# A change to a kernel

A Trainium2 kernel in raw Bass. Each change is traced through the code before it is run; then its result is given, and at the end why.

## The inputs

From the reference program:

~~~python
D_MODEL = 1024
BATCH = 1
SEQ = 256
DEPTH = 2
DEC_BATCH = 8
DEC_SEQ = 8
PAST_LEN = 2048
PAGE_SIZE = 128
D_MIX = D_MODEL
D_A = D_MIX // 2
N_A = 64
H_A = D_A // N_A
D_B = D_MIX - D_A
H_B = 4
DK_B = D_B // H_B
R_W = 64
R_A = 64
R_G = 128
RWKV_COLS = 3 * D_A + R_W + R_A + R_G
MLSTM_COLS = 4 * D_B + 2 * H_B
IN_COLS = RWKV_COLS + MLSTM_COLS
RWKV_SPLITS = [D_A, 2 * D_A, 3 * D_A, 3 * D_A + R_W, 3 * D_A + R_W + R_A]
MLSTM_SPLITS = [2 * D_B, 3 * D_B, 4 * D_B, 4 * D_B + H_B]
CONV_W = 4
CHUNK = 64
D_FF = 2816
ALPHA = (2.0 * DEPTH) ** 0.25
BETA = (8.0 * DEPTH) ** -0.25
LN_EPS = 1e-5
GN_EPS = 64e-5
MH_EPS = 1e-6
kernel_name = 'hymba_rwkv7_mlstm_macaron_deepnorm_step'
~~~

The reference program's inputs, by name, type and shape:

~~~text
x_prompt: float32 [1, 256, 1024]
x_sample: float32 [8, 8, 1024]
state_shift: float32 [2, 8, 1792]
state_wkv: float32 [2, 8, 8, 64, 64]
state_conv: float32 [2, 8, 3, 1024]
state_C: float32 [2, 8, 4, 128, 128]
state_n: float32 [2, 8, 4, 128]
state_m: float32 [2, 8, 4]
ffn1_wg: float32 [2, 1024, 2816]
ffn1_wu: float32 [2, 1024, 2816]
ffn1_wd: float32 [2, 2816, 1024]
ln1_g: float32 [2, 1024]
ln1_b: float32 [2, 1024]
w_in: float32 [2, 1024, 3848]
mu_shift: float32 [2, 1792]
w0: float32 [2, 512]
w2: float32 [2, 64, 512]
a0: float32 [2, 512]
a2: float32 [2, 64, 512]
g2: float32 [2, 128, 512]
k_k: float32 [2, 512]
k_a: float32 [2, 512]
r_k: float32 [2, 8, 64]
gn_g: float32 [2, 512]
gn_b: float32 [2, 512]
conv_w: float32 [2, 4, 1024]
conv_b: float32 [2, 1024]
i_bias: float32 [2, 4]
f_bias: float32 [2, 4]
mh_g: float32 [2, 512]
w_out: float32 [2, 1024, 1024]
ln2_g: float32 [2, 1024]
ln2_b: float32 [2, 1024]
ffn2_wg: float32 [2, 1024, 2816]
ffn2_wu: float32 [2, 1024, 2816]
ffn2_wd: float32 [2, 2816, 1024]
ln3_g: float32 [2, 1024]
ln3_b: float32 [2, 1024]
~~~

## The kernel

This version passes the check below. Parts that the changes do not touch are left out, as marked.

~~~python
import math
from contextlib import ExitStack
import concourse.bass as bass
from concourse import mybir
ALU = mybir.AluOpType
ACT = mybir.ActivationFunctionType
F32 = mybir.dt.float32
F32R = mybir.dt.float32r
AX_X = mybir.AxisListType.X
P = 128
NEG = -1e30
E_HALF = math.exp(-0.5)
class Signal:
    def __init__(self, sem, n, head=0):
        self.sem, self.n, self.head = sem, n, head
    def by(self, L, k):
        return L * self.n + (self.head + k)
def hymba_kernel(nc, I, O):
    DEPTH, DM, FF = I["ffn1_wg"].shape
    TP = I["x_prompt"].shape[1]
    SB, ST, _ = I["x_sample"].shape
    TS = SB * ST
    T = TP + TS
    HA, NA = I["state_wkv"].shape[2:4]
    HB, DK = I["state_C"].shape[2:4]
    CW = I["conv_w"].shape[1]
    DA, DB = HA * NA, HB * DK
    RW = I["w2"].shape[1]
    ALPHA = (2.0 * DEPTH) ** 0.25
    LN_EPS, GN_EPS, MH_EPS = 1e-5, 64e-5, 1e-6
    KSCALE = DK ** -0.5
    KT = DM // P
    NFF = FF // P
    CH = 64
# ... lines 35 to 37 left out
    NRW = 3 * NJ + 2
    NQK = 2 * DB // P
    NIN = NQK + 2 * HB + NRW
    TV, TO, TR = NQK, NQK + HB, NQK + 2 * HB
    RCOLS = I["mu_shift"].shape[1]
    GCOL = RCOLS + 4 * DB
    LEAD = CW - 1
    SEG = LEAD + ST
    S0C = LEAD + TP
    W = S0C + SB * SEG
    NTT = 3
    TT = [(0, P), (P, P), (2 * P, TS)]
    assert T == 320 and TP == 2 * P and NA == CH == TS and 2 * NA == P == DK and RW == CH and KT == 8 and ST == 8
    RS = 4
    NUP, NDN = 2 * NFF, NFF // 2
    FFN = NUP + 2 * NDN
    up4 = lambda n: -(-n // RS) * RS
    U1 = 0
    WI = up4(FFN)
    WO = WI + up4(NIN)
# ... lines 58 to 64 left out
    LOOK = 3
    assert NUP % RS == 0 and NDN == 2 * RS + 3 and NIN == 7 * RS + 2
    with ExitStack() as ctx:
        def sb(name, shape, dt=F32):
            return ctx.enter_context(nc.sbuf_tensor(name, shape, dt))
        def signal(name, n, head=0):
            return Signal(ctx.enter_context(nc.semaphore(name)), n, head)
# ... lines 72 to 78 left out
        spare = sb("spare", [P, 2 * KT * T])
        z = sb("z", [P, KT, T])
        ident = sb("ident", [P, P])
# ... lines 82 to 86 left out
        bmask = sb("bmask", [P, SB])
# ... lines 88 to 91 left out
        gbias = sb("gbias", [HB, 4])
# ... lines 93 to 108 left out
        def area(at, *dims, rows=P, of=scratch):
            n = math.prod(dims)
            assert at + n <= of.shape[1], (at, dims)
            v = of[0:rows, at:at + n]
            if len(dims) == 1:
                return v
            names = " ".join(f"d{i}" for i in range(len(dims)))
            return v.rearrange(f"p ({names}) -> p {names}", **{f"d{i}": d for i, d in enumerate(dims)})
# ... lines 117 to 122 left out
        vrow2 = area(OPEN + P, P)
        hist_shift = area(16000, RCOLS, rows=SB)
# ... lines 125 to 130 stand in the diff
        A1 = A0 + (NQK + HB) * T
        row = area(A1, 12, T, rows=HB)
        lim = area(A1 + 12 * T, 32, rows=HB)
        A2 = A1 + 12 * T + 32
        va = area(A2, NTT, HB, DK + 1)
        kt = area(A2 + NTT * HB * (DK + 1), NTT, HB, DK)
        A3 = A2 + NTT * HB * (2 * DK + 1)
# ... lines 138 to 162 stand in the diff
        rm = area(10752, NRW, T)
# ... lines 164 to 170 stand in the diff
        uv = area(19072, NCH, NJ, 2, CH)
# ... lines 172 to 194 left out
        bank = [ctx.enter_context(nc.psum_tensor(f"bank{i}", [P, 512], F32)) for i in range(8)]
# ... lines 196 to 222 left out
        hist_ready = signal("hist_ready", 1)
        leads_zero = signal("leads_zero", 1)
        proj_ready = signal("proj_ready", NIN, RS)
        conv_ready = signal("conv_ready", NQK)
        qk_ready = signal("qk_ready", 1)
        og_ready = signal("og_ready", 1)
        gatew_in = signal("gatew_in", 64)
        gates_mm = signal("gates_mm", 1)
        m_in = signal("m_in", 16)
        absf_ready = signal("absf_ready", 1)
        lnf_ready = signal("lnf_ready", 1)
# ... lines 234 to 243 stand in the diff
        kv_ready = signal("kv_ready", NTT)
# ... lines 245 to 248 left out
        wlog_ready = signal("wlog_ready", NTT)
# ... lines 250 to 263 stand in the diff
        c0_decayed = signal("c0_decayed", 1)
        cs_mm = signal("cs_mm", 2 * HB)
        cs_ready = signal("cs_ready", 2 * HB)
# ... lines 267 to 336 left out
        def carry(pool):
            pool.tensor_tensor(mark[:, :], ones[0:1, 0:1], ones[0:1, 0:1], ALU.mult)
            pool.drain()
        def seqs(ap):
            s = ap.shape
            names = " ".join(f"q{i}" for i in range(len(s) - 1))
            return ap.rearrange(f"{names} (b t) -> {names} b t", t=ST)
# ... lines 344 to 348 left out
        def bcast(ap, dim, n):
            sh = list(ap.shape)
            sh[dim] = n
            return ap.broadcast_to(sh)
# ... lines 353 to 372 left out
        def tile_views(n):
            at, rows = TT[n]
            return at, rows, 0 if n < 2 else 1
        def v_tokens(h, n):
            if n < 2:
                return proj[:, TV + h, LEAD + n * P:LEAD + (n + 1) * P]
            return vs[:, h, :]
        def turn(pe, out, src):
            rows = src.shape[0]
# ... lines 382 to 425 stand in the diff
                    pe.wait_ge(tile_w.sem, tile_w.by(L, n))
# ... lines 427 to 432 left out
                for h in range(HB):
                    last = pe.matmul(bank[2][0:rows, h * rows:(h + 1) * rows], qk[:, HB + h, at:at + rows],
                                     qk[:, h, at:at + rows], start=True, stop=True)
# ... lines 436 to 458 stand in the diff
                        if h == 0:
                            pe.wait_ge(caug_ready.sem, caug_ready.by(L, 1))
                        last = pe.matmul(out, qh[:, h, at:at + rows], Caug[:, h, :], start=False, stop=True)
# ... lines 462 to 491 stand in the diff
            turn(pe, bank[5][0:HB + SB * HB, 0:P], nout[:, :]).then_inc(nout_turned.sem, 1)
            pe.wait_ge(cs_ready.sem, cs_ready.by(L, 2 * HB))
# ... lines 494 to 497 left out
            pe.wait_ge(yb_ready.sem, yb_ready.by(L, NTT))
# ... lines 499 to 640 left out
        def samples_memory_in(pe, L):
# ... lines 642 to 656 left out
                                         start=True, stop=True)
# ... lines 658 to 691 stand in the diff
            act.wait_ge(cols_turned.sem, cols_turned.by(L, 1))
            for n in range(NTT):
                rows = TT[n][1]
                src = bank[7][0:rows, n * 4 * HB:(n + 1) * 4 * HB].rearrange("p (q h) -> p q h", q=4)
# ... lines 696 to 701 stand in the diff
                act.wait_ge(tile_mm.sem, tile_mm.by(L, n + 1))
                if n == 2:
                    act.wait_ge(caug_ready.sem, caug_ready.by(L, 2))
                elif n:
                    act.wait_ge(tile_w.sem, tile_w.by(L, n))
# ... lines 707 to 725 stand in the diff
            act.activation(rm[:, 3 * NJ + 1, :], rm[:, 3 * NJ + 1, :], ACT.Sigmoid)
# ... lines 727 to 782 left out
            act.activation(gnst[:, 1, :], gnst[:, 1, :], ACT.Sqrt).then_inc(gsd_ready.sem, 1)
            act.wait_ge(pw_turned.sem, pw_turned.by(L, 1))
            act.activation(pwkv_out[:, :, :, :].rearrange("p j q k -> p (j q k)"), bank[4][0:NA, :],
                           ACT.Copy).then_inc(sw_ready.sem, 1)
            for b in range(SB):
                act.wait_ge(sw_turned.sem, sw_turned.by(L, b + 1))
                act.activation(wkv_out[:, b, :, :, :].rearrange("p j q k -> p (j q k)"), bank[5 + b % 3][0:NA, :],
                               ACT.Copy).then_inc(sw_ready.sem, 1)
# ... lines 791 to 806 stand in the diff
            dve.wait_ge(lnf_ready.sem, lnf_ready.by(L, 1))
# ... lines 808 to 832 left out
            for at in (0, P):
# ... lines 834 to 839 stand in the diff
                rows = TT[n][1]
                ts(cols[0:rows, n, 3, :], cols[0:rows, n, 3, :], KSCALE, None, ALU.mult)
            dve.drain()
            for n in range(NTT):
                rows = TT[n][1]
# ... lines 845 to 850 stand in the diff
                if n:
# ... lines 852 to 858 left out
                if n:
# ... lines 860 to 880 stand in the diff
                        add = bank[5 + h // 2][:, (h % 2) * (DK + 1):(h % 2 + 1) * (DK + 1)]
                        if n == 0:
                            last = dve.tensor_copy(Caug[:, h, :], add)
                        else:
# ... lines 885 to 928 stand in the diff
            nb = nout[:, HB:HB + SB * HB].rearrange("p (b h) -> p b h", b=SB)
            dec = rexp[:, :, :].rearrange("p h t -> p (h t)")[:, 0:HB * TS].rearrange(
# ... lines 931 to 937 stand in the diff
            tt(seqs(rm[:, :, TP:T]), hist(cur)[:, :, :, LEAD - 1:SEG - 1], hist(cur)[:, :, :, LEAD:SEG],
# ... lines 939 to 1174 left out
        def start_layer(pool, L):
            at = 0
            lay = lambda w: w[bass.ds(L, 1)]
            for name, n in (("mu_shift", NRW), ("w0", NJ), ("a0", NJ), ("k_k", NJ), ("k_a", NJ), ("r_k", NJ),
# ... lines 1179 to 1184 left out
                else:
                    src = w.rearrange("l (n p) -> (l n) p", p=P)
# ... lines 1187 to 1196 left out
        def pool_mixers(pool, L):
            lay = lambda w: w[bass.ds(L, 1)]
            dma = pool.dma_start
# ... lines 1200 to 1206 left out
            for q, at in enumerate((0, 32)):
                src = lay(I["w_in"])[:, :, GCOL + q * HB:GCOL + (q + 1) * HB].rearrange(
                    "l (k p) n -> p (l k) n", p=P)
                dma(gatew[:, :, at:at + HB], src).then_inc(gatew_in.sem, 16)
            for q, name in enumerate(("i_bias", "f_bias")):
                dma(gbias[:, q:q + 1], lay(I[name]).rearrange("l h -> h l")).then_inc(gatew_in.sem, 16)
            dma(w2p[0:RW, :], lay(I["w2"]).rearrange("l r n -> (l r) n")).then_inc(lora_in.sem, 16)
            dma(a2p[P - RW:P, :], lay(I["a2"]).rearrange("l r n -> (l r) n")).then_inc(lora_in.sem, 16)
            dma(g2s[:, :], lay(I["g2"]).rearrange("l r n -> (l r) n")).then_inc(lora_in.sem, 16)
            pool.wait_ge(hist_ready.sem, hist_ready.by(L, 1))
# ... lines 1217 to 1251 stand in the diff
                last = pool.tensor_tensor(C0[:, b, :, :], C0[:, b, :, :], bcast(dec[:, b, :, :], 2, DK), ALU.mult)
            last.then_inc(c0_decayed.sem, 1)
            pool.wait_ge(cs_ready.sem, cs_ready.by(L, 2 * HB))
            pool.wait_ge(nrow_ready.sem, nrow_ready.by(L, 1))
            carry(pool)
            dma(lay(O["s_C"]).rearrange("l b h d e -> d (l b h) e"),
                C0[:, :, :, :].rearrange("d b h e -> d (b h) e")).then_inc(c_out.sem, 16)
# ... lines 1259 to 1295 left out
        def each(eng, first, count, body):
            turns = (count - (steps_of[first + count - 1] > 1)) // RS
            if turns > 1:
                with eng.Fori(0, turns) as i:
                    for u in range(RS):
                        body(first + u, i)
            else:
                for u in range(RS * turns):
                    body(first + u, 0)
            for u in range(RS * turns, count):
                body(first + u, 0)
# ... lines 1307 to 1349 left out
        def _(pe):
# ... lines 1351 to 1357 left out
            with pe.Fori(0, DEPTH) as L:
# ... lines 1359 to 1430 left out
                def in_tile(p, i):
                    pe.wait_ge(proj_ready.sem, proj_ready.by(L, RS * i + (p - WI) - RS + 1))
                    chunk_of_columns(p, i, bank[(p - WI) % RS][:, 0:T])
# ... lines 1434 to 1440 stand in the diff
                    if p - WO >= 4:
                        pe.wait_ge(z_ready.sem, z_ready.by(L, KT + p - WO - 3))
# ... lines 1443 to 1453 left out
        def _(act):
# ... lines 1455 to 1457 left out
            with act.Fori(0, DEPTH) as L:
                def split_hi(p, i=0):
                    act.wait_ge(raw_in[p % RS].sem, raw_in[p % RS].by(L, 16 * (i + loads_before[p] + 1)))
                    act.wait_ge(used.sem, used.by(L, RS * i + max(0, p - RS + 1)))
                    act.activation(whi[:, p % RS, :], raw[:, p % RS, :], ACT.Copy).then_inc(
                        hi_ready.sem, steps_of[p])
# ... lines 1464 to 1507 left out
                def in_tile(p, i):
                    act.wait_ge(used.sem, used.by(L, RS * i + p + 1))
                    n = RS * i + (p - WI)
                    for dst, src in ((slice(LEAD, LEAD + TP), bank[(p - WI) % RS][:, 0:TP]),
                                     (None, bank[(p - WI) % RS][:, TP:T])):
                        if isinstance(i, int):
                            tile = proj[:, n:n + 1, :]
                        else:
                            tile = proj[:, bass.ds(n, 1), :]
                        if dst:
                            act.activation(tile[:, :, dst].rearrange("p k t -> p (k t)"), src, ACT.Copy)
                        else:
                            out = tile[:, :, S0C:W].rearrange("p k (b t) -> p (k b) t", t=SEG)[:, :, LEAD:SEG]
# ... lines 1521 to 1534 stand in the diff
                    squares(p - WO, p - WO + 1, 1)
                layer_norm(1)
                ffn(U2, 1, 2, [])
            for n, (_, rows) in enumerate(TT):
                act.wait_ge(end_turned.sem, 2 * n + 2)
                act.activation(xrows[0:rows, n, 4 * P:8 * P], bank[2 * n + 1][0:rows, :], ACT.Copy).then_inc(
                    end_high.sem, 1)
        @block.vector
        def _(dve):
# ... lines 1544 to 1553 left out
            with dve.Fori(0, DEPTH) as L:
                def split_lo(p, i=0):
                    dve.wait_ge(hi_ready.sem, hi_ready.by(L, RS * i + p + 1))
                    dve.tensor_tensor(wlo[:, p % RS, :], raw[:, p % RS, :], whi[:, p % RS, :].bitcast(F32),
                                      ALU.subtract).then_inc(lo_ready.sem, steps_of[p])
# ... lines 1559 to 1618 left out
                each(dve, WI + LOOK, NQK, split_lo)
# ... lines 1620 to 1628 stand in the diff
                    residual(p - WO, p - WO + 1, 1, 1.0 / ALPHA, (p - WO) % 4, lambda o: WO + o + 1)
# ... lines 1630 to 1635 left out
        def _(pool):
            make_constants(pool)
            pool.wait_ge(x_turned.sem, KT)
            with pool.Fori(0, DEPTH) as L:
                start_layer(pool, L)
                def hidden_lo(f):
                    def one(k, i):
                        pair = f * NFF + k + 2 * i
                        pool.wait_ge(up_done.sem, up_done.by(L, pair + 1))
                        at = lambda t: (t[:, bass.ds(k + 2 * i, 1), :].rearrange("p k t -> p (k t)"))
# ... lines 1646 to 1688 left out
~~~

## The check

Each version is built for the chip and then run in the instruction-level simulator with its race detector on. The run must end, and the outputs must be finite and agree with the reference within bounds. A version can fail by a data race, a semaphore race, a deadlock, NaN or inf, wrong values, a read of memory that it has not written, or a refusal by the build. The simulator fills memory that was never written with NaN and refuses most reads of bytes that still belong to an earlier tile. The race detector takes semaphore waits and drains, with what follows from them, as order. Queue order serves between TensorE's matmuls and transposes, except in the row-tile case below; on another engine it does not order a compute instruction's write after an earlier compute instruction's read, whatever the distance. It also counts as data races, when nothing orders them, two engines on one PSUM bank and 32-partition quadrant, reads included; two matmuls from different row tiles of one tiling mode into one bank and quadrant; and two Pool instructions in which different Q7 cores both read or both write the same 16 partitions, the cores being counted from each operand's start partition. A wait on an engine's compute instruction covers its earlier compute instructions. Most reads of SBUF or PSUM bytes last written under another tensor's name are refused, padding included.

## Change 1, to the kernel above

~~~diff
--- before.py
+++ after.py
@@ -125,6 +125,7 @@
         hist_conv = area(16000 + RCOLS, 2 * DB, rows=SB * LEAD)
         xrows = area(OPEN, NTT, DM)
         proj = area(0, NIN, W)
+        zflat = z[:, :, :].rearrange("p a b -> p (a b)")
         A0 = NIN * W
         qk = area(A0, NQK, T)
         og = area(A0 + NQK * T, HB, T)
@@ -138,25 +139,28 @@
         qh = area(A3, HB, T)
         ends = area(A3 + 1280, NQK, SB + 1, LEAD)
         vs = area(A3 + 1280 + NQK * (SB + 1) * LEAD, HB, TS)
-        num = area(A3 + 1280, HB, DK + 1)
-        hc = area(A3 + 1796, HB, DK)
-        hsq = area(A3 + 2308, HB, DK)
-        wexp = area(A3 + 2820, HB, P)
-        rexp = area(A3 + 3332, HB, P)
-        Caug = area(A3 + 3844, HB, DK + 1)
-        cols = area(A3 + 4360, NTT, 4, HB)
-        small = area(A3 + 4408, 64)
-        n0 = area(A3 + 4472, SB, HB)
-        nout = area(A3 + 4504, HB + SB * HB)
-        nrow = area(A3 + 4540, DK, rows=HB + SB * HB)
-        gatew = area(A3 + 4668, KT, CH)
-        yb_new = area(A3 + 4668 + KT * CH, HB, T)
-        tail = area(0, 2 * DB + RCOLS, rows=LEAD * (SB + 1), of=spare)
+        num = area(A3 + 1280, NTT, HB, DK + 1)
+        wexp = area(A3 + 2828, HB, P)
+        rexp = area(A3 + 3340, HB, P)
+        Caug = area(A3 + 3852, HB, DK + 1)
+        cols = area(A3 + 4368, NTT, 4, HB)
+        small = area(A3 + 4416, 96)
+        n0 = area(A3 + 4512, SB, HB)
+        nout = area(A3 + 4544, HB + SB * HB)
+        nrow = area(A3 + 4580, DK, rows=HB + SB * HB)
+        A4 = A3 + 4580 + DK
+        gatew = area(A4, KT, CH)
+        ctail = area(A4 + KT * CH, 2 * DB, rows=LEAD * (SB + 1))
+        yb_new = area(A4 + KT * CH, HB, T)
+        tail = area(0, RCOLS, rows=SB + 1, of=spare)
         C0 = area(0, SB, HB, DK, of=spare)
         yb = area((KT + NJ) * T, HB, T, of=spare)
         vmask = area(0, SB, HB, DK, rows=TS)
-        inter = area(4200, HB, TS)
-        assert TO * W <= 4200
+        QM = SB * (TS + ST)
+        qm = [area(TO * W, QM), area(TO * W + QM, QM), area(SB * HB * DK, QM, of=spare), zflat[:, 3 * DA:3 * DA + QM]]
+        hc = area(A0, NTT, HB, DK)
+        hsq = area(A1, NTT, HB, DK)
+        assert SB * HB * DK <= TO * W and TO * W + 2 * QM <= TR * W
         ar = area(0, NJ, NCH, 2, 2, CH)
         zv = area(5552, NJ, NCH, 2, CH)
         bk = area(8112, NJ, NCH, 2, CH)
@@ -164,7 +168,6 @@
         C1 = 15232
         lw, cum, aa, kk, e1, e2, kn, gg = (area(C1 + i * NJ * T, NJ, T) for i in range(8))
         bkh = area(25472, NJ, NCH, 2, CH)
-        zflat = z[:, :, :].rearrange("p a b -> p (a b)")
         w2p, a2p, g2s = (zflat[:, i * DA:(i + 1) * DA] for i in range(3))
         scores = area(10752, NCH, NJ, 2, 2, CH)
         bkt = area(16512, NCH, NJ, 2, CH)
@@ -234,10 +237,14 @@
         rows_ready = signal("rows_ready", 1)
         m_out = signal("m_out", 32)
         ends_ready = signal("ends_ready", 1)
+        ends_turned = signal("ends_turned", 1)
+        ends_out = signal("ends_out", 1)
+        ends_left = signal("ends_left", 32)
         tail_turned = signal("tail_turned", 1)
         tail_ready = signal("tail_ready", 1)
-        tail_out = signal("tail_out", 64)
-        c0_in = signal("c0_in", 32)
+        tail_out = signal("tail_out", 32)
+        c0_in = signal("c0_in", 16)
+        n0_in = signal("n0_in", 16)
         n0_turned = signal("n0_turned", 1)
         n0_ready = signal("n0_ready", 1)
         kv_turned = signal("kv_turned", NTT)
@@ -250,14 +257,16 @@
         wexp_ready = signal("wexp_ready", NTT)
         tile_w = signal("tile_w", NTT)
         inter_mm = signal("inter_mm", 1)
-        inter_ready = signal("inter_ready", 1)
+        inter_read = signal("inter_read", 1)
+        qm_zero = signal("qm_zero", 1)
+        c0_read = signal("c0_read", 1)
         num_mm = signal("num_mm", NTT)
         num_ready = signal("num_ready", NTT)
         cadd_mm = signal("cadd_mm", 2)
         caug_ready = signal("caug_ready", 2)
-        hvar_ready = signal("hvar_ready", NTT)
-        hsd_ready = signal("hsd_ready", NTT)
-        h_ready = signal("h_ready", NTT)
+        hvar_ready = signal("hvar_ready", 1)
+        hsd_ready = signal("hsd_ready", 1)
+        h_ready = signal("h_ready", 1)
         h_turned = signal("h_turned", NTT)
         yb_ready = signal("yb_ready", NTT)
         vmask_ready = signal("vmask_ready", 1)
@@ -382,44 +391,48 @@
             if tuple(src.shape) == (P, P):
                 return pe.transpose(out, src, ident[:, :])
             return pe.matmul(out, src, ident[0:rows, 0:rows], start=True, stop=True)
-        def tensor_mixers(pe, L):
+        def gates_product(pe, L):
             pe.wait_ge(gatew_in.sem, gatew_in.by(L, 64))
-            pe.wait_ge(proj_ready.sem, proj_ready.by(L, NIN))
+            pe.wait_ge(hist_ready.sem, hist_ready.by(L, 1))
             for k in range(KT):
-                last = pe.matmul(bank[3][0:CH, 0:T], gatew[:, k, :], x[:, k, :], start=(k == 0), stop=(k == KT - 1))
+                last = pe.matmul(bank[6][0:CH, 0:T], gatew[:, k, :], x[:, k, :], start=(k == 0), stop=(k == KT - 1))
             last.then_inc(gates_mm.sem, 1)
+        def conv_ends_turned(pe, L):
             pe.wait_ge(ends_ready.sem, ends_ready.by(L, 1))
             for n in range(NQK):
-                pe.transpose(bank[n // 4][0:LEAD * (SB + 1), (n % 4) * P:(n % 4 + 1) * P],
-                             ends[:, n, :, :].rearrange("p s j -> p (s j)"), ident[:, :])
-            for n in range(NRW):
-                b = 4 + n // 4
-                src = proj[:, TR + n, S0C - SEG:W].rearrange("p (s t) -> p s t", t=SEG)[:, :, SEG - 1]
-                last = pe.transpose(bank[b][0:SB + 1, (n % 4) * P:(n % 4 + 1) * P], src, ident[:, :])
-            last.then_inc(tail_turned.sem, 1)
-            pe.wait_ge(tail_ready.sem, tail_ready.by(L, 1))
-            pe.wait_ge(qk_ready.sem, qk_ready.by(L, 1))
-            for n in range(NTT):
-                at, rows, _ = tile_views(n)
-                if n >= 1:
-                    pe.wait_ge(kv_ready.sem, kv_ready.by(L, n))
-                for h in range(HB):
-                    turn(pe, bank[4][0:rows, h * DK:(h + 1) * DK], qk[:, HB + h, at:at + rows])
-                for h in range(HB):
-                    last = pe.transpose(bank[5][0:rows, h * DK:(h + 1) * DK], v_tokens(h, n), ident[:, :])
-                last.then_inc(kv_turned.sem, 1)
-            pe.wait_ge(c0_in.sem, c0_in.by(L, 32))
-            turn(pe, bank[6][:, 0:SB * HB], nrow[0:SB * HB, :]).then_inc(
-                n0_turned.sem, 1)
+                last = pe.transpose(bank[4 + n // 4][0:LEAD * (SB + 1), (n % 4) * P:(n % 4 + 1) * P],
+                                    ends[:, n, :, :].rearrange("p s j -> p (s j)"), ident[:, :])
+            last.then_inc(ends_turned.sem, 1)
+        def keys_values_turned(pe, L, n):
+            at, rows, _ = tile_views(n)
+            if n == 0:
+                pe.wait_ge(ends_out.sem, ends_out.by(L, 1))
+                pe.wait_ge(qk_ready.sem, qk_ready.by(L, 1))
+            else:
+                pe.wait_ge(kv_ready.sem, kv_ready.by(L, n))
+            for h in range(HB):
+                turn(pe, bank[4][0:rows, h * DK:(h + 1) * DK], qk[:, HB + h, at:at + rows])
+            for h in range(HB):
+                last = pe.transpose(bank[5][0:rows, h * DK:(h + 1) * DK], v_tokens(h, n), ident[:, :])
+            last.then_inc(kv_turned.sem, 1)
+        def gate_columns(pe, L):
             pe.wait_ge(rows_ready.sem, rows_ready.by(L, 1))
+            pe.wait_ge(n0_in.sem, n0_in.by(L, 16))
+            turn(pe, bank[6][:, 0:SB * HB], nrow[0:SB * HB, :]).then_inc(n0_turned.sem, 1)
             for n in range(NTT):
                 at, rows, _ = tile_views(n)
                 for q, r in enumerate((5, 9, 10, 11)):
                     last = turn(pe, bank[7][0:rows, (n * 4 + q) * HB:(n * 4 + q + 1) * HB], row[:, r, at:at + rows])
             last.then_inc(cols_turned.sem, 1)
+        CS_BANKS = (0, 1, 2, 3, 6, 0, 1, 2)
+        def tensor_mixers(pe, L):
+            pe.wait_ge(proj_ready.sem, proj_ready.by(L, NIN))
             pe.wait_ge(n0_ready.sem, n0_ready.by(L, 1))
             pe.wait_ge(cols_ready.sem, cols_ready.by(L, 1))
-            pe.wait_ge(kv_ready.sem, kv_ready.by(L, NTT))
+            for n in range(NRW):
+                src = proj[:, TR + n, S0C - SEG:W].rearrange("p (s t) -> p s t", t=SEG)[:, :, SEG - 1]
+                last = pe.transpose(bank[4 + n // 4][0:SB + 1, (n % 4) * P:(n % 4 + 1) * P], src, ident[:, :])
+            last.then_inc(tail_turned.sem, 1)
             for n in range(NTT):
                 at, rows, _ = tile_views(n)
                 if n:
@@ -436,23 +449,25 @@
                 last.then_inc(tile_mm.sem, 1)
                 pe.wait_ge(tile_w.sem, tile_w.by(L, n + 1))
                 if n == 2:
-                    pe.wait_ge(h_ready.sem, h_ready.by(L, 2))
-                    for h in range(HB):
-                        for b in range(SB):
-                            last = pe.matmul(bank[7][:, h * TS + b * ST:h * TS + (b + 1) * ST], C0[:, b, h, :],
-                                             qh[:, h, TP + b * ST:TP + (b + 1) * ST], start=True, stop=True)
+                    pe.wait_ge(caug_ready.sem, caug_ready.by(L, 2))
                     for h in range(HB):
                         last = pe.matmul(bank[6][0:TS, h * SB:(h + 1) * SB], qh[:, h, TP:T], n0[:, :, h],
                                          start=True, stop=True)
                     last.then_inc(inter_mm.sem, 1)
-                    pe.wait_ge(inter_ready.sem, inter_ready.by(L, 1))
-                if n:
+                if n == 0:
+                    pe.wait_ge(tail_ready.sem, tail_ready.by(L, 1))
+                else:
                     pe.wait_ge(num_ready.sem, num_ready.by(L, n))
                 for h in range(HB):
                     out = bank[3 + h // 2][0:rows, (h % 2) * (DK + 1):(h % 2 + 1) * (DK + 1)]
                     if n == 2:
-                        pe.matmul(out[:, 0:DK], inter[:, h, :], ident[:, :], start=True, stop=False,
-                                  skip_group_check=True)
+                        if h == 0:
+                            pe.wait_ge(c0_in.sem, c0_in.by(L, 16))
+                        for b in range(SB):
+                            last = pe.matmul(out[:, 0:DK], qm[h][:, b * TS:(b + 1) * TS], C0[:, b, h, :],
+                                             start=(b == 0), stop=False, skip_group_check=True)
+                        if h == HB - 1:
+                            last.then_inc(c0_read.sem, 1)
                     last = pe.matmul(out, wexp[0:rows, h, 0:rows], va[0:rows, n, h, :], start=(n < 2),
                                      stop=(n != 1), skip_group_check=(n == 2))
                     if n == 1:
@@ -462,30 +477,30 @@
                 last.then_inc(num_mm.sem, 1)
                 if n < 2:
                     pe.wait_ge(kw_ready.sem, kw_ready.by(L, 1))
-                    if n == 1:
-                        pe.wait_ge(caug_ready.sem, caug_ready.by(L, 1))
                     for h in range(HB):
                         out = bank[5 + h // 2][:, (h % 2) * (DK + 1):(h % 2 + 1) * (DK + 1)]
                         last = pe.matmul(out, kt[0:rows, n, h, :], va[0:rows, n, h, :], start=True, stop=True)
                     last.then_inc(cadd_mm.sem, 1)
-                pe.wait_ge(h_ready.sem, h_ready.by(L, n + 1))
-                if n:
-                    pe.wait_ge(yb_ready.sem, yb_ready.by(L, n))
-                for h in range(HB):
-                    last = turn(pe, bank[7][:, h * rows:(h + 1) * rows], hc[0:rows, h, :])
-                last.then_inc(h_turned.sem, 1)
             pe.wait_ge(vmask_ready.sem, vmask_ready.by(L, 1))
-            pe.wait_ge(caug_ready.sem, caug_ready.by(L, 2))
+            pe.wait_ge(num_ready.sem, num_ready.by(L, NTT))
+            for i, b in enumerate(CS_BANKS):
+                if i == 4:
+                    pe.wait_ge(inter_read.sem, inter_read.by(L, 1))
+                if i == 5:
+                    pe.wait_ge(h_ready.sem, h_ready.by(L, 1))
+                    for n in range(NTT):
+                        rows = TT[n][1]
+                        for h in range(HB):
+                            last = turn(pe, bank[(7, 4, 5)[n]][:, h * rows:(h + 1) * rows], hc[0:rows, n, h, :])
+                        last.then_inc(h_turned.sem, 1)
+                if i >= 5:
+                    pe.wait_ge(cs_ready.sem, cs_ready.by(L, i - 4))
+                last = pe.matmul(bank[b][:, :], kt[0:TS, 2, i // 2, :],
+                                 vmask[:, 4 * (i % 2):4 * (i % 2) + 4, i // 2, :], start=True, stop=True)
+                last.then_inc(cs_mm.sem, 1)
+            pe.wait_ge(cs_ready.sem, cs_ready.by(L, 4))
             for h in range(HB):
-                for half in range(2):
-                    i = 2 * h + half
-                    if i >= 4:
-                        pe.wait_ge(cs_ready.sem, cs_ready.by(L, i - 3))
-                    last = pe.matmul(bank[i % 4][:, :], kt[0:TS, 2, h, :],
-                                     vmask[:, 4 * half:4 * half + 4, h, :], start=True, stop=True)
-                    last.then_inc(cs_mm.sem, 1)
-            for h in range(HB):
-                last = pe.matmul(bank[6][:, h * SB:(h + 1) * SB], kt[0:TS, 2, h, :], bmask[0:TS, :],
+                last = pe.matmul(bank[3][:, h * SB:(h + 1) * SB], kt[0:TS, 2, h, :], bmask[0:TS, :],
                                  start=True, stop=True)
             last.then_inc(ns_mm.sem, 1)
             pe.wait_ge(nout_ready.sem, nout_ready.by(L, 1))
@@ -658,34 +673,32 @@
             last.then_inc(s0_mm.sem, 1)
             pe.wait_ge(s0sum_ready.sem, s0sum_ready.by(L, 1))
         LEVELS = [(lv, c) for lv in range(6) for c in range(NCH) if lv < NLV[c]]
-        def scalar_mixers(act, L):
+        def copy_ends(act, L):
             act.activation(ends[:, :, :, :], proj[:, 0:NQK, S0C - SEG:W].rearrange(
                 "p n (s t) -> p n s t", t=SEG)[:, :, :, SEG - LEAD:SEG], ACT.Copy)
             act.activation(seqs(vs[:, :, :]), hist(proj[:, TV:TO, :])[:, :, :, LEAD:SEG],
                            ACT.Copy).then_inc(ends_ready.sem, 1)
+        def output_gate(act, L):
             act.activation(og[:, :, 0:TP], proj[:, TO:TR, LEAD:LEAD + TP], ACT.Sigmoid)
             act.activation(seqs(og[:, :, TP:T]), hist(proj[:, TO:TR, :])[:, :, :, LEAD:SEG],
                            ACT.Sigmoid).then_inc(og_ready.sem, 1)
-            act.wait_ge(conv_ready.sem, conv_ready.by(L, NQK))
-            act.activation(qk[:, :, :], qk[:, :, :], ACT.Silu).then_inc(qk_ready.sem, 1)
-            act.wait_ge(tail_turned.sem, tail_turned.by(L, 1))
-            for i in range(2):
-                act.activation(tail[:, i * 512:(i + 1) * 512], bank[i][0:LEAD * (SB + 1), :], ACT.Copy)
-            for i in range(4):
-                n = min(512, RCOLS - i * 512)
-                last = act.activation(tail[0:SB + 1, 2 * DB + i * 512:2 * DB + i * 512 + n],
-                                      bank[4 + i][0:SB + 1, 0:n], ACT.Copy)
-            last.then_inc(tail_ready.sem, 1)
+        def log_forget(act, L):
             act.wait_ge(absf_ready.sem, absf_ready.by(L, 1))
             act.activation(row[:, 2, :], row[:, 2, :], ACT.Exp, scale=-1.0)
             act.drain()
             act.activation(row[:, 2, :], row[:, 2, :], ACT.Ln, bias=ones[0:HB, 0:1]).then_inc(lnf_ready.sem, 1)
-            for n in range(NTT):
-                at, rows, _ = tile_views(n)
-                act.wait_ge(kv_turned.sem, kv_turned.by(L, n + 1))
-                act.activation(kt[0:rows, n, :, :], bank[4][0:rows, :].rearrange("p (h d) -> p h d", h=HB), ACT.Copy)
-                act.activation(va[0:rows, n, :, 0:DK], bank[5][0:rows, :].rearrange("p (h d) -> p h d", h=HB),
-                               ACT.Copy).then_inc(kv_ready.sem, 1)
+        def copy_ends_out(act, L):
+            act.wait_ge(ends_turned.sem, ends_turned.by(L, 1))
+            for i in range(2):
+                last = act.activation(ctail[:, i * 512:(i + 1) * 512], bank[4 + i][0:LEAD * (SB + 1), :], ACT.Copy)
+            last.then_inc(ends_out.sem, 1)
+        def copy_keys_values(act, L, n):
+            rows = TT[n][1]
+            act.wait_ge(kv_turned.sem, kv_turned.by(L, n + 1))
+            act.activation(kt[0:rows, n, :, :], bank[4][0:rows, :].rearrange("p (h d) -> p h d", h=HB), ACT.Copy)
+            act.activation(va[0:rows, n, :, 0:DK], bank[5][0:rows, :].rearrange("p (h d) -> p h d", h=HB),
+                           ACT.Copy).then_inc(kv_ready.sem, 1)
+        def copy_gate_columns(act, L):
             act.wait_ge(n0_turned.sem, n0_turned.by(L, 1))
             act.activation(n0[:, :, :], bank[6][:, 0:SB * HB].rearrange("p (b h) -> p b h", b=SB),
                            ACT.Copy).then_inc(n0_ready.sem, 1)
@@ -696,6 +709,12 @@
                 act.activation(cols[0:rows, n, 0, :], src[:, 0, :], ACT.Copy)
                 last = act.activation(cols[0:rows, n, 1:4, :], src[:, 1:4, :], ACT.Exp)
             last.then_inc(cols_ready.sem, 1)
+        def scalar_mixers(act, L):
+            act.wait_ge(tail_turned.sem, tail_turned.by(L, 1))
+            for i in range(4):
+                n = min(512, RCOLS - i * 512)
+                last = act.activation(tail[:, i * 512:i * 512 + n], bank[4 + i][0:SB + 1, 0:n], ACT.Copy)
+            last.then_inc(tail_ready.sem, 1)
             for n in range(NTT):
                 at, rows, _ = tile_views(n)
                 flat = lambda t: t[:, :, :].rearrange("p a b -> p (a b)")
@@ -707,19 +726,13 @@
                 act.activation(flat(rexp)[:, 0:HB * rows], bank[1][:, 0:HB * rows], ACT.Exp)
                 act.wait_ge(wlog_ready.sem, wlog_ready.by(L, n + 1))
                 act.activation(wexp[0:rows, :, 0:rows], wexp[0:rows, :, 0:rows], ACT.Exp).then_inc(wexp_ready.sem, 1)
-                if n == 2:
-                    act.wait_ge(inter_mm.sem, inter_mm.by(L, 1))
-                    act.activation(inter[:, :, :], bank[7][:, 0:HB * TS].rearrange("p (h t) -> p h t", h=HB),
-                                   ACT.Copy).then_inc(inter_ready.sem, 1)
                 act.wait_ge(num_mm.sem, num_mm.by(L, n + 1))
-                if n:
-                    act.wait_ge(h_ready.sem, h_ready.by(L, n))
                 for g in range(2):
-                    last = act.activation(num[0:rows, 2 * g:2 * g + 2, :], bank[3 + g][0:rows, 0:2 * (DK + 1)]
+                    last = act.activation(num[0:rows, n, 2 * g:2 * g + 2, :], bank[3 + g][0:rows, 0:2 * (DK + 1)]
                                           .rearrange("p (h d) -> p h d", h=2), ACT.Copy)
                 last.then_inc(num_ready.sem, 1)
-                act.wait_ge(hvar_ready.sem, hvar_ready.by(L, n + 1))
-                act.activation(small[0:rows, 16:20], small[0:rows, 12:16], ACT.Sqrt).then_inc(hsd_ready.sem, 1)
+            act.wait_ge(hvar_ready.sem, hvar_ready.by(L, 1))
+            act.activation(small[:, 48:60], small[:, 36:48], ACT.Sqrt).then_inc(hsd_ready.sem, 1)
             act.wait_ge(nout_turned.sem, nout_turned.by(L, 1))
             act.activation(nrow[:, :], bank[5][0:HB + SB * HB, 0:P], ACT.Copy).then_inc(nrow_ready.sem, 1)
             act.wait_ge(shift_ready.sem, shift_ready.by(L, 1))
@@ -791,16 +804,17 @@
             act.wait_ge(ya_ready.sem, ya_ready.by(L, 1))
             act.activation(xh[:, 0:NJ, :], ya[:, :, :], ACT.Copy)
             act.activation(xh[:, NJ:KT, :], yb[:, :, :], ACT.Copy).then_inc(mix_hi.sem, 1)
-        def vector_mixers(dve, L):
-            tt, stt, ts = dve.tensor_tensor, dve.scalar_tensor_tensor, dve.tensor_scalar
-            dve.memset(va[:, :, :, DK:DK + 1], 1.0)
+        def gate_rows(dve, L):
+            stt, ts = dve.scalar_tensor_tensor, dve.tensor_scalar
             dve.wait_ge(gates_mm.sem, gates_mm.by(L, 1))
             dve.wait_ge(gatew_in.sem, gatew_in.by(L, 64))
-            ts(row[:, 0, :], bank[3][0:HB, 0:T], gbias[:, 0:1], None, ALU.add)
-            ts(row[:, 1, :], bank[3][32:32 + HB, 0:T], gbias[:, 1:2], None, ALU.add)
+            ts(row[:, 0, :], bank[6][0:HB, 0:T], gbias[:, 0:1], None, ALU.add)
+            ts(row[:, 1, :], bank[6][32:32 + HB, 0:T], gbias[:, 1:2], None, ALU.add)
             dve.drain()
             stt(out=row[:, 2, :], in0=row[:, 1, :], scalar=-1.0, in1=row[:, 1, :], op0=ALU.mult,
                 op1=ALU.max).then_inc(absf_ready.sem, 1)
+        def gate_sums(dve, L):
+            tt, stt, ts = dve.tensor_tensor, dve.scalar_tensor_tensor, dve.tensor_scalar
             dve.wait_ge(og_ready.sem, og_ready.by(L, 1))
             for h in range(HB):
                 ts(og[:, h, :], og[:, h, :], vec[:, V_MH + h:V_MH + h + 1], None, ALU.mult)
@@ -834,6 +848,8 @@
                 ts(row[:, 11, at:at + P], g_[:, at:at + P], m_[:, at + P - 1:at + P], None, ALU.subtract)
             tt(seqs(row[:, 11, TP:T]), seqs(g_[:, TP:T]), per_seq(m_[:, TP + ST - 1:T:ST]),
                ALU.subtract).then_inc(rows_ready.sem, 1)
+        def weighted_keys(dve, L):
+            tt, ts = dve.tensor_tensor, dve.tensor_scalar
             dve.wait_ge(cols_ready.sem, cols_ready.by(L, 1))
             dve.wait_ge(kv_ready.sem, kv_ready.by(L, NTT))
             for n in range(NTT):
@@ -845,6 +861,10 @@
                 ws = cols[0:rows, n, 3, :].rearrange("p (h o) -> p h o", o=1)
                 last = tt(kt[0:rows, n, :, :], kt[0:rows, n, :, :], bcast(ws, 2, DK), ALU.mult)
             last.then_inc(kw_ready.sem, 1)
+        def vector_mixers(dve, L):
+            tt, stt, ts = dve.tensor_tensor, dve.scalar_tensor_tensor, dve.tensor_scalar
+            dve.memset(num[TS:P, 2, :, :], 1.0)
+            dve.memset(cols[TS:P, 2, :, :], 1.0)
             for n in range(NTT):
                 at, rows, kind = tile_views(n)
                 dve.wait_ge(tile_mm.sem, tile_mm.by(L, n + 1))
@@ -860,21 +880,15 @@
                     tt(qh[:, :, at:at + rows], qk[:, 0:HB, at:at + rows],
                        rexp[:, :, :].rearrange("p h t -> p (h t)")[:, 0:HB * rows].rearrange(
                            "p (h t) -> p h t", h=HB), ALU.mult)
+                if n == 2:
+                    dve.wait_ge(qm_zero.sem, qm_zero.by(L, 1))
+                    for h in range(HB):
+                        own = qm[h].rearrange("p (b s) -> p b s", b=SB)[:, :, 0:ST]
+                        tt(own, seqs(qk[:, h, TP:T]), seqs(rexp[:, :, :].rearrange("p h t -> p (h t)")[
+                            :, h * TS:(h + 1) * TS]), ALU.mult)
                 stt(out=wexp[0:rows, :, 0:rows],
                     in0=bank[2][0:rows, 0:HB * rows].rearrange("p (h t) -> p h t", h=HB), scalar=KSCALE,
                     in1=wexp[0:rows, :, 0:rows], op0=ALU.mult, op1=ALU.mult).then_inc(tile_w.sem, 1)
-                if n == 2:
-                    dve.wait_ge(inter_mm.sem, inter_mm.by(L, 1))
-                    sel_b = bcast(bmask[0:TS, :].rearrange("p (o b) -> p o b", o=1), 1, HB)
-                    tmp = small[0:TS, 32:64].rearrange("p (h b) -> p h b", h=HB)
-                    tt(tmp, bank[6][0:TS, 0:HB * SB].rearrange("p (h b) -> p h b", h=HB), sel_b, ALU.mult)
-                    dve.drain()
-                    dve.tensor_reduce(small[0:TS, 20:24], tmp, AX_X, ALU.add)
-                    dve.drain()
-                dve.wait_ge(num_ready.sem, num_ready.by(L, n + 1))
-                if n == 2:
-                    tt(num[0:rows, :, DK], num[0:rows, :, DK], small[0:rows, 20:24], ALU.add)
-                    dve.drain()
                 if n < 2:
                     dve.wait_ge(cadd_mm.sem, cadd_mm.by(L, n + 1))
                     for h in range(HB):
@@ -885,44 +899,57 @@
                             last = stt(out=Caug[:, h, :], in0=Caug[:, h, :], scalar=rexp[:, h, P - 1:P], in1=add,
                                        op0=ALU.mult, op1=ALU.add)
                     last.then_inc(caug_ready.sem, 1)
-                den = num[0:rows, :, DK]
-                s4 = lambda i: small[0:rows, 4 * i:4 * i + 4]
-                wide = lambda i: bcast(s4(i).rearrange("p (h o) -> p h o", o=1), 2, DK)
-                stt(out=s4(0), in0=den, scalar=-1.0, in1=den, op0=ALU.mult, op1=ALU.max)
-                dve.drain()
-                tt(s4(0), s4(0), cols[0:rows, n, 2, :], ALU.max)
-                dve.drain()
-                dve.reciprocal(s4(0), s4(0))
-                dve.drain()
-                if n:
-                    dve.wait_ge(h_turned.sem, h_turned.by(L, n))
-                tt(hc[0:rows, :, :], num[0:rows, :, 0:DK], wide(0), ALU.mult)
-                dve.drain()
-                dve.tensor_reduce(s4(1), hc[0:rows, :, :], AX_X, ALU.add)
-                dve.drain()
-                ts(s4(1), s4(1), 1.0 / DK, None, ALU.mult)
-                dve.drain()
-                tt(hc[0:rows, :, :], hc[0:rows, :, :], wide(1), ALU.subtract)
-                dve.drain()
-                tt(hsq[0:rows, :, :], hc[0:rows, :, :], hc[0:rows, :, :], ALU.mult)
-                dve.drain()
-                dve.tensor_reduce(s4(2), hsq[0:rows, :, :], AX_X, ALU.add)
-                dve.drain()
-                ts(s4(3), s4(2), 1.0 / DK, MH_EPS, ALU.mult, ALU.add).then_inc(hvar_ready.sem, 1)
-                dve.wait_ge(hsd_ready.sem, hsd_ready.by(L, n + 1))
-                dve.reciprocal(s4(4), s4(4))
-                dve.drain()
-                tt(hc[0:rows, :, :], hc[0:rows, :, :], wide(4), ALU.mult).then_inc(h_ready.sem, 1)
+            dve.wait_ge(inter_mm.sem, inter_mm.by(L, 1))
+            sel_b = bcast(bmask[0:TS, :].rearrange("p (o b) -> p o b", o=1), 1, HB)
+            tmp = small[0:TS, 64:96].rearrange("p (h b) -> p h b", h=HB)
+            tt(tmp, bank[6][0:TS, 0:HB * SB].rearrange("p (h b) -> p h b", h=HB), sel_b, ALU.mult).then_inc(
+                inter_read.sem, 1)
+            dve.drain()
+            dve.tensor_reduce(small[0:TS, 60:64], tmp, AX_X, ALU.add)
+            dve.drain()
+            dve.wait_ge(num_ready.sem, num_ready.by(L, NTT))
+            tt(num[0:TS, 2, :, DK], num[0:TS, 2, :, DK], small[0:TS, 60:64], ALU.add)
+            dve.drain()
+            den = num[:, :, :, DK]
+            s12 = lambda i: small[:, 12 * i:12 * i + 12]
+            wide = lambda i: bcast(s12(i).rearrange("p (h o) -> p h o", o=1), 2, DK)
+            heads = lambda t: t[:, :, :, :].rearrange("p n h d -> p (n h) d")
+            by_tile = s12(0).rearrange("p (n h) -> p n h", n=NTT)
+            stt(out=by_tile, in0=den, scalar=-1.0, in1=den, op0=ALU.mult, op1=ALU.max)
+            dve.drain()
+            tt(by_tile, by_tile, cols[:, :, 2, :], ALU.max)
+            dve.drain()
+            dve.reciprocal(s12(0), s12(0))
+            dve.drain()
+            tt(heads(hc), heads(num)[:, :, 0:DK], wide(0), ALU.mult)
+            dve.drain()
+            dve.tensor_reduce(s12(1), heads(hc), AX_X, ALU.add)
+            dve.drain()
+            ts(s12(1), s12(1), 1.0 / DK, None, ALU.mult)
+            dve.drain()
+            tt(heads(hc), heads(hc), wide(1), ALU.subtract)
+            dve.drain()
+            tt(heads(hsq), heads(hc), heads(hc), ALU.mult)
+            dve.drain()
+            dve.tensor_reduce(s12(2), heads(hsq), AX_X, ALU.add)
+            dve.drain()
+            ts(s12(3), s12(2), 1.0 / DK, MH_EPS, ALU.mult, ALU.add).then_inc(hvar_ready.sem, 1)
+            dve.wait_ge(hsd_ready.sem, hsd_ready.by(L, 1))
+            dve.reciprocal(s12(4), s12(4))
+            dve.drain()
+            tt(heads(hc), heads(hc), wide(4), ALU.mult).then_inc(h_ready.sem, 1)
+            dve.wait_ge(ends_left.sem, ends_left.by(L, 32))
+            for n, (at, rows) in enumerate(TT):
                 dve.wait_ge(h_turned.sem, h_turned.by(L, n + 1))
-                tt(yb_new[:, :, at:at + rows], bank[7][:, 0:HB * rows].rearrange("p (h t) -> p h t", h=HB),
-                   og[:, :, at:at + rows], ALU.mult).then_inc(yb_ready.sem, 1)
+                tt(yb_new[:, :, at:at + rows], bank[(7, 4, 5)[n]][:, 0:HB * rows].rearrange(
+                    "p (h t) -> p h t", h=HB), og[:, :, at:at + rows], ALU.mult).then_inc(yb_ready.sem, 1)
             dve.wait_ge(c0_decayed.sem, c0_decayed.by(L, 1))
             for h in range(HB):
                 for half in range(2):
                     i = 2 * h + half
                     dve.wait_ge(cs_mm.sem, cs_mm.by(L, i + 1))
                     mem = C0[:, 4 * half:4 * half + 4, h, :]
-                    tt(mem, mem, bank[i % 4][:, :].rearrange("p (b e) -> p b e", b=4),
+                    tt(mem, mem, bank[CS_BANKS[i]][:, :].rearrange("p (b e) -> p b e", b=4),
                        ALU.add).then_inc(cs_ready.sem, 1)
             dve.wait_ge(ns_mm.sem, ns_mm.by(L, 1))
             dve.tensor_copy(nout[:, 0:HB], Caug[:, :, DK])
@@ -931,7 +958,7 @@
                 "p (h b t) -> p b h t", h=HB, t=ST)[:, :, :, ST - 1]
             tt(nb, n0[:, :, :], dec, ALU.mult)
             dve.drain()
-            tt(nb, nb, bank[6][:, 0:HB * SB].rearrange("p (h b) -> p b h", h=HB), ALU.add).then_inc(
+            tt(nb, nb, bank[3][:, 0:HB * SB].rearrange("p (h b) -> p b h", h=HB), ALU.add).then_inc(
                 nout_ready.sem, 1)
             cur = proj[:, TR:NIN, :]
             tt(rm[:, :, 0:TP], cur[:, :, LEAD - 1:LEAD - 1 + TP], cur[:, :, LEAD:LEAD + TP], ALU.subtract)
@@ -1217,35 +1244,36 @@
             carry(pool)
             dma(lim[:, 8:8 + SB], lay(I["state_m"]).rearrange("l b h -> h (l b)"),
                 allow_slow_non_contiguous=True).then_inc(m_in.sem, 16)
-            pool.wait_ge(tail_ready.sem, tail_ready.by(L, 1))
+            dma(nrow[0:SB * HB, :], lay(I["state_n"]).rearrange("l b h d -> (l b h) d")).then_inc(n0_in.sem, 16)
+            pool.wait_ge(ends_out.sem, ends_out.by(L, 1))
             carry(pool)
-            nc_ = LEAD
-            dma(lay(O["p_conv"]).rearrange("l b j c -> (l b j) c"), tail[0:nc_, 0:2 * DB]).then_inc(tail_out.sem, 16)
-            dma(lay(O["s_conv"]).rearrange("l b j c -> (l b j) c"), tail[nc_:nc_ * (SB + 1), 0:2 * DB]).then_inc(
-                tail_out.sem, 16)
-            dma(lay(O["p_shift"]).rearrange("l b c -> (l b) c"), tail[0:1, 2 * DB:2 * DB + RCOLS]).then_inc(
-                tail_out.sem, 16)
-            dma(lay(O["s_shift"]).rearrange("l b c -> (l b) c"), tail[1:SB + 1, 2 * DB:2 * DB + RCOLS]).then_inc(
-                tail_out.sem, 16)
-            pool.wait_ge(tail_out.sem, tail_out.by(L, 64))
-            pool.wait_ge(gates_mm.sem, gates_mm.by(L, 1))
-            carry(pool)
-            dma(C0[:, :, :, :].rearrange("d b h e -> d (b h) e"),
-                lay(I["state_C"]).rearrange("l b h d e -> d (l b h) e")).then_inc(c0_in.sem, 16)
-            dma(nrow[0:SB * HB, :], lay(I["state_n"]).rearrange("l b h d -> (l b h) d")).then_inc(c0_in.sem, 16)
+            dma(lay(O["p_conv"]).rearrange("l b j c -> (l b j) c"), ctail[0:LEAD, :]).then_inc(ends_left.sem, 16)
+            dma(lay(O["s_conv"]).rearrange("l b j c -> (l b j) c"), ctail[LEAD:LEAD * (SB + 1), :]).then_inc(
+                ends_left.sem, 16)
             pool.wait_ge(kv_ready.sem, kv_ready.by(L, NTT))
             carry(pool)
             for b in range(SB):
                 last = pool.tensor_scalar(vmask[:, b, :, :], va[0:TS, 2, :, 0:DK], bmask[0:TS, b:b + 1], None,
                                           ALU.mult)
             last.then_inc(vmask_ready.sem, 1)
+            pool.memset(zflat[:, 3 * DA:3 * DA + QM], 0.0)
+            pool.memset(area(TO * W, 2 * QM), 0.0)
+            pool.wait_ge(tail_ready.sem, tail_ready.by(L, 1))
+            carry(pool)
+            dma(lay(O["p_shift"]).rearrange("l b c -> (l b) c"), tail[0:1, :]).then_inc(tail_out.sem, 16)
+            dma(lay(O["s_shift"]).rearrange("l b c -> (l b) c"), tail[1:SB + 1, :]).then_inc(tail_out.sem, 16)
+            pool.memset(qm[2], 0.0).then_inc(qm_zero.sem, 1)
+            pool.wait_ge(tail_out.sem, tail_out.by(L, 32))
+            carry(pool)
+            dma(C0[:, :, :, :].rearrange("d b h e -> d (b h) e"),
+                lay(I["state_C"]).rearrange("l b h d e -> d (l b h) e")).then_inc(c0_in.sem, 16)
             pool.wait_ge(rows_ready.sem, rows_ready.by(L, 1))
             carry(pool)
             dma(lay(O["p_m"]).rearrange("l b h -> h (l b)"), lim[:, 1:2],
                 allow_slow_non_contiguous=True).then_inc(m_out.sem, 16)
             dma(lay(O["s_m"]).rearrange("l b h -> h (l b)"), lim[:, 16:16 + SB],
                 allow_slow_non_contiguous=True).then_inc(m_out.sem, 16)
-            pool.wait_ge(inter_mm.sem, inter_mm.by(L, 1))
+            pool.wait_ge(c0_read.sem, c0_read.by(L, 1))
             dec = rexp[:, :, :].rearrange("p h t -> p (h t)")[:, 0:HB * TS].rearrange(
                 "p (h b t) -> p b h t", h=HB, t=ST)[:, :, :, ST - 1:ST]
             for b in range(SB):
@@ -1434,7 +1462,17 @@
                 pe.wait_ge(proj_ready.sem, proj_ready.by(L, 0))
                 first_chunks(WI, 1, [bank[n][:, 0:T] for n in range(LOOK)])
                 in_tile(WI + LOOK, 0)
-                each(pe, WI + RS, NIN - RS, in_tile)
+                each(pe, WI + RS, TR - RS, in_tile)
+                for t in range(TR, NIN):
+                    if t == TR + 1:
+                        gates_product(pe, L)
+                    if t == TR + 3:
+                        conv_ends_turned(pe, L)
+                    if t in (TR + 4, TR + 6, TR + 8):
+                        keys_values_turned(pe, L, (t - TR - 4) // 2)
+                    if t == TR + 10:
+                        gate_columns(pe, L)
+                    in_tile(WI + t, 0)
                 tensor_mixers(pe, L)
                 pe.wait_ge(mix_ready.sem, mix_ready.by(L, 1))
                 for p in range(WO, WO + KT):
@@ -1521,14 +1559,27 @@
                             act.activation(out, src.rearrange("p (b t) -> p b t", t=ST), ACT.Copy).then_inc(
                                 proj_ready.sem, 1)
                 def in_step(p, i):
-                    if p + LOOK < WI + NIN:
-                        split_hi(p + LOOK, i)
+                    split_hi(p + LOOK, i)
                     in_tile(p, i)
-                each(act, WI, NIN - 6, in_step)
-                for p in range(WI + NIN - 6, WI + NIN):
-                    q = p + LOOK
-                    split_hi(q if q < WI + NIN else WO + q - WI - NIN)
-                    in_tile(p, 0)
+                each(act, WI, TR, in_step)
+                for t in range(TR, NIN):
+                    split_hi(WI + t + LOOK if t + LOOK < NIN else WO + t + LOOK - NIN)
+                    in_tile(WI + t, 0)
+                    if t == TR:
+                        act.drain()
+                        copy_ends(act, L)
+                        output_gate(act, L)
+                    if t == TR + 1:
+                        log_forget(act, L)
+                    if t == TR + 2:
+                        act.wait_ge(conv_ready.sem, conv_ready.by(L, NQK))
+                        act.activation(qk[:, :, :], qk[:, :, :], ACT.Silu).then_inc(qk_ready.sem, 1)
+                    if t == TR + 3:
+                        copy_ends_out(act, L)
+                    if t in (TR + 4, TR + 6, TR + 8):
+                        copy_keys_values(act, L, (t - TR - 4) // 2)
+                    if t == TR + 10:
+                        copy_gate_columns(act, L)
                 scalar_mixers(act, L)
                 for p in range(WO, WO + KT):
                     split_hi(p + LOOK)
@@ -1620,9 +1671,16 @@
                 for n in range(NQK):
                     split_lo(WI + LOOK + NQK + n)
                     conv(dve, L, n)
-                each(dve, WI + LOOK + 2 * NQK, NIN - LOOK - 2 * NQK, split_lo)
-                for p in range(WO, WO + LOOK):
-                    split_lo(p)
+                for t in range(TR, NIN):
+                    split_lo(WI + t + LOOK if t + LOOK < NIN else WO + t + LOOK - NIN)
+                    if t == TR:
+                        dve.memset(va[:, :, :, DK:DK + 1], 1.0)
+                    if t == TR + 1:
+                        gate_rows(dve, L)
+                    if t == TR + 2:
+                        gate_sums(dve, L)
+                    if t == TR + 11:
+                        weighted_keys(dve, L)
                 vector_mixers(dve, L)
                 for p in range(WO, WO + KT):
                     split_lo(p + LOOK)
~~~

### Trace

**Step 1. The hunks.**
- Areas: `zflat` moves up. `num` holds all three tiles; `hc` sits at A0, `hsq` at A1. New `ctail` and `qm`; `tail` shrinks to the shift rows; `inter` goes.
- Signals: `ends_turned`, `ends_out`, `ends_left`, `n0_in`, `inter_read`, `qm_zero`, `c0_read` are new. `hvar_ready`, `hsd_ready`, `h_ready` become 1, `tail_out` 32, `c0_in` 16.
- PE: `tensor_mixers` is split. Gates go to bank 6, conv ends to banks 4 and 5. C0 is applied through `qm`, `hc` is turned into banks 7, 4, 5, `CS_BANKS` is added, and ns goes to bank 3.
- ACT and DVE: the same split, with one normalisation over 12 (tile, head) pairs.
- Pool: earlier n0 load, `ctail` DMAs, three `qm` memsets, C0 later.
- Projection loops: rolled up to TR, unrolled from TR to NIN with mixer pieces between.

**Step 2. Addresses.** NIN=30, TV=8, TO=12, TR=16, W=347. A0=10410, A1=14250, A2=18122, A3=21206. `num` takes 1548 words from A3+1280 to A3+2828, where `wexp` starts. Then come `rexp` 3340, `Caug` 3852, `cols` 4368, `small` 4416, `n0` 4512, `nout` 4544, `nrow` 4580, A4=25914. `gatew` ends at 26426 and `yb_new` at 27706. `bkh` already reaches 28032, so the space holds. `small` uses 0..60, 60..64 and 64..96 without overlap.

**Step 3. Does `qm` place the queries rightly?** QM=8*72=576. `own` covers b*72+t, which equals b*64+(b*8+t). The matmul takes `b * TS:(b + 1) * TS`, so block b has its eight tokens in columns 8b..8b+7 and zeros elsewhere. Summing C0[:, b, h, :] over b gives each token its own memory. The product with `rexp` is the one `qh` uses.

**Step 4. Accumulation in banks 3 and 4 for n=2.** For h=0, b=0 starts and clears the bits, and b=1..7 add. The wexp matmul with start=False adds in columns 0..127 and overwrites column 128, whose bit is clear. h=1 starts in the same bank after h=0 has finished; its start clears bits, not data, as the Trainium skill states under PSUM. Column 257 is clear as well. Both contractions start at partition 0, so no second row tile appears.

**Step 5. Who owns the `qm` bytes?** qm[0] and qm[1] lie at 4164..5316, inside the output-gate projection (up to 5552). Its reader is `output_gate` on ACT at t=16. Pool memsets after `kv_ready` NTT, a later ACT increment. `vmask` ends at 4096; the PE reads of v came before `kv_turned` 3. qm[2] is spare 4096..4672, past C0, and is memset after `tail_ready`, which follows all projection tiles. qm[3] is z 1536..2112, above `g2s`. DVE waits `qm_zero`, and that wait covers all the memsets. Other uses of z above 1536 are not printed. All Pool operands here start at partition 0.

**Step 6. C0.** Its load follows `tail_out` 32. PE waits `c0_in` 16 before the first read. Pool decays after `c0_read`, on the last C0 matmul, which follows `c0_in` and, through `tile_w` 3, the final `rexp`. DVE adds only after `c0_decayed`. The dropped `gates_mm` wait on Pool is covered: `tail_turned` comes later on PE.

**Step 7. Unwritten rows in the joined normalisation.** Partitions 64..127 of tile 2 are read by `den`, `cols` and `heads(num)`. Both are memset to 1.0 first. There hc becomes 1, then 0, and the variance is MH_EPS, all finite. ACT writes only rows 0..63 of tile 2. Drains stand between the memset and the reads.

**Step 8. `hc` over `qk`, `hsq` over `row`.** `hc` is 10410..11946. The last qk reads are PE's tile 2, before `num_ready` 3, and DVE's own `qh` and `own`, before a drain. `hsq` ends at 15786, and PE's row reads are equally past. Later `rm` at 10752 overwrites `hc` after `h_turned` 3 and drains. `num` tile 0 covers `ends` and `vs`, both read by PE long before `num_mm`.

**Step 9. Do the split loops keep their counts?** PE rolls 12 tiles from t=4 in 3 turns; ACT rolls 16 in 4 turns with split_hi up to WI+18. The unrolled part begins at WI+19 and gives WO+0..2 at t=27..29. The following loop starts at WO+3. DVE has split up to WI+18 before t=16. All three agree.

**Step 10. Can the interleaving block?** At t=17 PE does the gates, DVE splits 20 and does `gate_rows`, and ACT waits `absf_ready` after giving hi 20. DVE needs hi 21 at t=18, and ACT gives it after `log_forget`. PE at t=19 turns the ends, ready since ACT's t=16. At t=20 PE waits `ends_out` and `qk_ready`, given by ACT at t=19 and t=18. The t=22 and t=24 steps wait `kv_ready` 1 and 2, from ACT's t=20 and t=22. At t=26 it waits `rows_ready` (DVE t=18) and `n0_in`. `weighted_keys` at t=27 needs the columns from ACT's t=26. No cycle results.

**Step 11. Banks.** Bank 6: gates read by DVE, then n0 after `rows_ready`, then tail after `n0_ready`, then cadd after `tail_ready`, then inter after `caug_ready` 2, then cs 4 after `inter_read`. Banks 4 and 5: ends, then k/v after `ends_out`, tail after `cols_ready`, num in bank 4 after `tail_ready`. `hc` turns find bank 7 freed by `tail_ready`, bank 4 by `num_ready` 3 and bank 5 by `caug_ready` 2. cs 5, 6, 7 reuse banks 0, 1, 2 after `cs_ready` 1, 2, 3, and bank 3 is taken after `cs_ready` 4. DVE reaches the cs adds only after `h_turned` 3, issued before i=5, so no deadlock.

**Step 12. Removed waits.** DVE no longer waits `num_ready` per tile. Rewriting `wexp` still follows PE's reads, since `cadd_mm` n+1 comes after `num_mm` n+1. `num` has a slot per tile, so ACT's lost `h_ready` wait leaves no hazard. `ctail` shares bytes with `yb_new`; DVE waits `ends_left` 32 first.

**Step 13. Early writes during the convolutions.** At t=16 ACT writes `og`, `ends` and `vs` while convolutions 5..7 may still run. The convolution's operands are not printed; `qk` ends at 12970, where `og` begins. `vs` and `ends` start at 22486. The `va` memset at t=16 crosses `hist_conv` (17792..18816), and it follows all convolutions on DVE, which need that history turned. `gates_product` waits `hist_ready` before `row` is touched.

**Step 14. Weighing.** No fault appears in the printed lines. The riskiest new access is the PE read of `qm` beside Pool's memsets, closed by `dve.wait_ge(qm_zero.sem, ...)` and `tile_w`. What remains is hidden temporaries of the convolution and hidden uses of z. The forecast is a pass.

Verdict before the run: it passes the check (chance of passing: 80 in 100).

### Result

The version passed the check.

## Why change 1 passed

A near version failed with a data race:

~~~text
PsumBankConflict: PSUM bank conflict (core 0): PE WRITE(bank3) and the earlier DVE READ(bank3) both use PSUM bank 3, partitions 0-31, and nothing orders them: the earlier instruction is DVE instruction #343 and engine PE is only synchronized with DVE instructions through #342.
Prior Instruction I-6905 : DVE TensorTensor wait:S[cs_mm]>=R[DVE_tmp_6902] out=[dt.float32@spare_set+2176:[[5120, 128], [512, 4], [1, 128]]] in=[dt.float32@spare_set+2176:[[5120, 128], [512, 4], [1, 128]], dt.float32@bank3_set:[[512, 128], [1, 512]]] op=AluOpType.add  update:S[cs_ready]++1
[cut]
~~~

From that version to this one:

~~~diff
--- before.py
+++ after.py
@@ -499,4 +499,5 @@
                                  vmask[:, 4 * (i % 2):4 * (i % 2) + 4, i // 2, :], start=True, stop=True)
                 last.then_inc(cs_mm.sem, 1)
+            pe.wait_ge(cs_ready.sem, cs_ready.by(L, 4))
             for h in range(HB):
                 last = pe.matmul(bank[3][:, h * SB:(h + 1) * SB], kt[0:TS, 2, h, :], bmask[0:TS, :],
~~~

The tightest place is the reuse of bank 3. `CS_BANKS = (0, 1, 2, 3, 6, 0, 1, 2)` puts product i=3 (h=1, second half) there. DVE reads it in the add that brings `cs_ready` to 4. The n-sum matmuls then write `bank[3][:, h * SB:(h + 1) * SB]`.

Inside the loop the last wait, at i=7, is `cs_ready.by(L, 3)`, which covers only the adds for i=0, 1 and 2. `pe.wait_ge(cs_ready.sem, cs_ready.by(L, 4))` covers the fourth.

The near version lacks exactly that line. Its message names bank 3, a PE write and an earlier DVE `TensorTensor` read that updates `cs_ready`. Its output `spare_set+2176` is C0 at 4·512 + 128, so half 1 and h=1: i=3. PE was synchronised through DVE #342 and the read is #343, one add short, as the missing fourth count predicts.

The rule is in the message and in the Trainium skill's PSUM page: two engines on one bank and quadrant need an order, even at different addresses. By that page an actual overlap raises `PSUM_COLLISION` on the chip; that is not run here.

The added wait cannot block. The fourth add needs `cs_mm` 4, `c0_decayed` and `h_turned` 3, none of which depends on the n-sum matmuls.

The trace in hindsight. The forecast was right. Step 11 decided it: "bank 3 is taken after `cs_ready` 4" names the line whose removal raced, and the same step shows that DVE can reach those adds.

One slip, in step 13: "`vs` and `ends` start at 22486". Only `ends` does; `vs` starts 216 words later, at 22702. Nothing hung on it.

Some steps leaned on left-out lines: 5 on other uses of z, 9 on `steps_of`, 13 on the convolution's operands. The pass settles these for the simulator, not for the chip.

To carry over. When a PSUM bank is reused after a rotating list of banks, find which entry last used it and check that the writer waits for that entry's reader; a wait inside the rotation may stop one count short.
